# A change to a kernel

A Trainium2 kernel in raw Bass. Each change is traced through the code before it is run; then its result is given, and at the end why.

## The inputs

From the reference program:

~~~python
D_MODEL = 1024
BATCH = 1
SEQ = 256
DEPTH = 2
DEC_BATCH = 1
DEC_SEQ = 32
PAST_LEN = 256
CHUNK = 64
Q_BLOCK = 128
A_HEADS = 8
A_KV_HEADS = 2
A_HEAD_DIM = 64
IDX_HEADS = 8
IDX_DIM = 64
TOPK_MAX = 256
B_HEADS = 4
B_KEY_DIM = 128
B_VAL_DIM = 128
CONV_WIDTH = 4
D_FF = 2816
N_EXPERTS = 8
TOP_K = 2
D_FF_EXPERT = 3584
LN_EPS = 1e-5
RMS_EPS = 1e-6
DEEPNORM_ALPHA = (2 * DEPTH) ** 0.25
DEEPNORM_BETA = (8 * DEPTH) ** -0.25
A_Q = A_HEADS * A_HEAD_DIM
A_KV = A_KV_HEADS * A_HEAD_DIM
B_QK = B_HEADS * B_KEY_DIM
B_V = B_HEADS * B_VAL_DIM
B_CONV_CH = 2 * B_QK + B_V
SPLIT_WIDTHS = (A_Q, A_KV, A_KV, IDX_HEADS * IDX_DIM, IDX_DIM, IDX_HEADS,
                B_CONV_CH, B_HEADS, B_HEADS, B_V, 2 * D_MODEL)
SPLIT_POINTS = tuple(int(s) for s in np.cumsum(SPLIT_WIDTHS)[:-1])
D_IN = int(sum(SPLIT_WIDTHS))
N_DENSE = (DEPTH + 1) // 2
N_MOE = DEPTH // 2
ALIBI_SLOPES = tuple(2.0 ** (-8.0 * (h + 1) / A_HEADS) for h in range(A_HEADS))
~~~

The reference program's inputs, by name, type and shape:

~~~text
x_prompt: float32 [1, 256, 1024]
x_sample: float32 [1, 32, 1024]
cache_k: float32 [2, 1, 256, 2, 64]
cache_v: float32 [2, 1, 256, 2, 64]
cache_idx_k: float32 [2, 1, 256, 64]
state_conv: float32 [2, 1, 3, 1536]
state_gdn: float32 [2, 1, 4, 128, 128]
ln_in_g: float32 [1024]
ln_in_b: float32 [1024]
w_in: float32 [2, 1024, 5456]
conv_w: float32 [2, 4, 1536]
a_log: float32 [2, 4]
dt_bias: float32 [2, 4]
gnorm_g: float32 [2, 128]
w_oa: float32 [2, 512, 1024]
w_ob: float32 [2, 512, 1024]
w_out: float32 [2, 1024, 1024]
ln1_g: float32 [2, 1024]
ln1_b: float32 [2, 1024]
ln2_g: float32 [2, 1024]
ln2_b: float32 [2, 1024]
ffn_w1: float32 [1, 1024, 2816]
ffn_w3: float32 [1, 1024, 2816]
ffn_w2: float32 [1, 2816, 1024]
moe_router: float32 [1, 1024, 8]
moe_w1: float32 [1, 8, 1024, 3584]
moe_w3: float32 [1, 8, 1024, 3584]
moe_w2: float32 [1, 8, 3584, 1024]
~~~

## The kernel

This version passes the check below. Parts that the changes do not touch are left out, as marked.

~~~python
from contextlib import ExitStack
import concourse.bass as bass
from concourse import mybir
F32 = mybir.dt.float32
F32R = mybir.dt.float32r
I32 = mybir.dt.int32
U32 = mybir.dt.uint32
ALU = mybir.AluOpType
ACT = mybir.ActivationFunctionType
AX = mybir.AxisListType
P = 128
D = 1024
KD = D // P
SEQ, DEC, PAST = 256, 32, 256
T = SEQ + DEC
TILES = [(0, 128), (128, 128), (256, DEC)]
NT = len(TILES)
DEPTH = 2
CHUNK = 64
A_HEADS, A_KV, HD = 8, 2, 64
# ... lines 21 to 29 left out
O_KA = O_QA + A_HEADS * HD
O_VA = O_KA + A_KV * HD
O_QI = O_VA + A_KV * HD
O_KI = O_QI + IH * HD
O_WI = O_KI + HD
# ... lines 35 to 39 left out
K_CACHE = SEQ
K_SMP = SEQ + PAST
NK = SEQ + PAST + DEC
KEYS = [(0, SEQ), (0, SEQ), (K_CACHE, PAST + DEC)]
NSEL = [min(256, s // 4) for _, s in KEYS]
VT = [[0, 1], [0, 1], [2, 3, 4]]
CI = (CW - 1) + SEQ + (CW - 1) + DEC
CO = CI - (CW - 1)
C_SMP = SEQ + CW - 1
# ... lines 49 to 56 left out
def program(nc, A, OUT, upto=99):
    ctx = ExitStack()
    with ctx:
        def sb(name, shape, dt=F32):
            return ctx.enter_context(nc.sbuf_tensor(name, shape, dt))
        def sem(name):
            return ctx.enter_context(nc.semaphore(name))
        ps = [ctx.enter_context(nc.psum_tensor(f"ps{b}", [P, 512], F32)) for b in range(8)]
# ... lines 65 to 77 left out
        ident = sb("ident", [P, P])
# ... lines 79 to 85 left out
        before = sb("before", [P, P])
# ... lines 87 to 89 left out
        adm = sb("adm", [P, 2, SEQ])
# ... lines 91 to 100 left out
        cT, arena, zT, slopes, distr, identr, away, slopes4, identr4, itmp, _, oaT, obT = layout(
            ("cT", [P, CT, CO]), ("arena", [P, ARENA]), ("zT", [P, B_HEADS, T]),
            ("slopes", [P, A_HEADS, P], F32R),
# ... lines 104 to 106 left out
            ("pad", [P, OAB0 - CT * CO - B_HEADS * T - ARENA - A_HEADS * P - (2 * NT + 1) * (PAST + DEC) - 4 * P]), ("oaT", [P, 4, T]), ("obT", [P, 4, T]))
# ... lines 108 to 152 left out
        ar = Area()
        qaT = ar(4, SEQ)
        qaS = ar(4 * DEC)
        kT = ar(NK)
        kiT = ar(NK)
        qiT = ar(4, SEQ)
        qiS = ar(4 * DEC)
        wabT = ar(T)
        vtok = ar(5, A_KV * HD)
        cin = ar(CT, CI)
        vT = ar(T)
        ktok = ar(2, A_KV * HD)
        kitok = ar(2, 2 * HD)
        crow = ar(CCH)
        cw = ar(CT, 8)
        last = ar(CT, 6)
        SMAX = PAST + DEC
        RELU0 = ar.at
        relu01 = ar(2 * IH, SEQ)
        probT = arena[:, RELU0 + IH * SEQ:RELU0 + 2 * IH * SEQ]
        PROB0 = ar.at
        prob = ar(A_HEADS, SEQ)
        relu2 = arena[:, PROB0:PROB0 + 2 * SMAX].rearrange("p (a s) -> p a s", a=2)
        prob2 = relu2
# ... lines 177 to 183 stand in the diff
        rden = ar(NT, A_HEADS)
        wis = ar(NT, IH)
        STORED0 = ARENA - T - NT * (A_KV + 1) * HD
        assert ar.at <= STORED0, (ar.at, STORED0)
        ar.at = STORED0
        knew = ar(NT, A_KV * HD)
        inew = ar(NT, HD)
# ... lines 191 to 204 left out
        def project_units(l):
# ... lines 206 to 212 left out
            for k in (0, 4):
                v = slot(len(units), (4, 512)).rearrange("p k (c a x) -> p k c a x", a=2, x=HD)
                unit(*[(v[:, q, :, a, :], w[:, k + q, O_QA + 256 * a:O_QA + 256 * a + 256]
                        .rearrange("p (c x) -> p c x", x=HD)) for q in range(4) for a in range(2)])
# ... lines 217 to 225 left out
        def merge_units(l):
# ... lines 227 to 236 left out
            for j in range(4):
# ... lines 238 to 240 left out
                unit(*[(v[HD * a:HD * a + HD, 0:4, :], A["w_oa"][l][256 * a:256 * a + 256, c:c + 256].rearrange("(q d) n -> d q n", d=HD))
# ... lines 242 to 312 left out
        def split_high(act, n, experts=0):
# ... lines 314 to 318 left out
            nc.scalar.activation(wh[:, k % WS, :], ring[:, s:s + SLOT], ACT.Copy).then_inc(hi_ready, 1)
# ... lines 320 to 344 left out
        def pair_high(act, l, j):
            n = pair_unit(l, j)
            have(act, n)
            act.wait_ge(unit_used, n + 2 - RING)
            w, h, _ = pair_slots(l, j)
            nc.scalar.activation(h, w, ACT.Copy).then_inc(ph_ready, 1)
# ... lines 351 to 356 left out
        def pair_low(dve, l, j):
            dve.wait_ge(ph_ready, N_PAIR * l + j + 1)
            w, h, r = pair_slots(l, j)
            nc.vector.tensor_tensor(r, w, h.bitcast(F32), ALU.subtract).then_inc(pl_ready, 1)
# ... lines 361 to 364 left out
        def inputs_high(act, at, pairs):
            for j, (x, h, _) in enumerate(pairs):
                nc.scalar.activation(h, x, ACT.Copy).then_inc(x_high, 1)
# ... lines 368 to 393 left out
        with nc.Block() as block:
# ... lines 395 to 404 left out
            def _(pool):
                c = chain(pool, "pool")
                c.link(nc.gpsimd.memset(ident[:], 0.0))
                c.link(nc.gpsimd.affine_select(out=ident[:], in_=ident[:], compare_op=ALU.not_equal, fill=1.0, base=0,
# ... lines 409 to 416 left out
            def _(pe):
                pe.wait_ge(const_ready, 1)
                pe.wait_ge(ln_in, 160)
                nc.tensor.transpose(ps[0][:, 0:80], lnrow, ident[0:80, 0:80]).then_inc(ln_turned, 1)
# ... lines 421 to 428 left out
        def masks(pool):
# ... lines 430 to 445 left out
            for a in range(0, P, CHUNK):
                s = slice(a, a + CHUNK)
                c.link(nc.gpsimd.memset(cumU[s, s], 1.0))
                c.link(nc.gpsimd.memset(blk[s, s], 1.0))
            for i in range(2):
                for half in range(2):
                    k0 = (2 * i + half + 1) * CHUNK
                    if k0 < SEQ:
                        c.link(nc.gpsimd.memset(adm[half * CHUNK:half * CHUNK + CHUNK, i, k0:SEQ], NEG))
# ... lines 455 to 476 left out
            c(nc.gpsimd.tensor_copy(d16[0:CHUNK, CHUNK:P], ident[0:CHUNK, 0:CHUNK]))
            c.link(nc.gpsimd.tensor_copy(d16[CHUNK:P, CHUNK:P], ident[CHUNK:P, CHUNK:P]))
# ... lines 479 to 485 left out
        def norm(call, j, g_vec=None, b_vec=None, final=False):
            gb = gb_all
            with nc.Block() as block:
# ... lines 489 to 541 left out
                def _(pe):
                    idle_products(0 if final else 0)
                    for k in range(0 if final else KD):
                        for i, (t0, n) in enumerate(TILES):
                            if k == 0:
                                pe.wait_ge(hat_ready, i + 1)
                            ins = nc.tensor.transpose(ps[k][:, t0:t0 + P], resid[:, i, P * k:P * k + P], ident[:])
# ... lines 549 to 556 left out
        def idle_products(times):
            for _ in range(times):
                nc.tensor.matmul(ps[7][:], ident[:], ident[:].unsqueeze(1).to_broadcast([P, 4, P]), start=True, stop=True)
# ... lines 560 to 576 left out
        def moments(act, q):
# ... lines 578 to 580 left out
            nc.scalar.activation(mean, ps[S][:, 0:T], ACT.Copy, scale=1.0 / D).then_inc(nst_ready, 1)
# ... lines 582 to 625 left out
        def gates_out(act, l, q0, q1):
            for q in range(q0, q1):
# ... lines 628 to 635 left out
                if q % 2 == 0 and GATE_PAIR + q // 2 + 2 < N_PAIR:
                    pair_high(act, l, GATE_PAIR + q // 2 + 2)
# ... lines 638 to 641 left out
        it_done, it_read, pen_ready, away_ready = (sem("it_done"), sem("it_read"), sem("pen_ready"),
                                                   sem("away_ready"))
        wi_turned, wi_ready, twin_ready, wmix_ready = sem("wi_turned"), sem("wi_ready"), sem("twin_ready"), sem("wmix_ready")
        sum_done, sum_read = sem("sum_done"), sem("sum_read")
        prm_in, sm_dve, sm_act, g_ready = sem("prm_in"), sem("sm_dve"), sem("sm_act"), sem("g_ready")
        sq_ready, conv_stored = sem("sq_ready"), sem("conv_stored")
# ... lines 648 to 654 stand in the diff
        gtri = [arena[:, GTRI0 + H4 * BD * i:GTRI0 + H4 * BD * (i + 1)].rearrange("p (h t) -> p h t", h=H4) for i in range(NT)]
        sm = Area(dsm)
        prm = sm(2, H4)
        gn = sm(2)
        sp_ = sm(3, NT * H4).rearrange("p a (i h) -> p a i h", i=NT)
        lb, gv, nG, beta, eT, bE, vbf, kbGf, sq_, ssw, s2, rr = [sm(NT, H4) for _ in range(12)]
# ... lines 661 to 667 left out
        P_KI, P_QI, P_QA, P_KA, P_VA, P_CV, P_Z = 0, 1, 5, 9, 10, 11, 23
# ... lines 669 to 671 left out
        LG0 = [0, 4, 8]
        LGN = 10
# ... lines 674 to 676 left out
        def front(l):
            u0 = first["project", l]
            def turn_bank(k):
                return ps[3 + (k % 4 if k < 10 else k % 2)][:, :]
            def logit_bank(i, g):
                return ps[5 + (LG0[i] + g) % 2][:, :]
            def probT_view(ck, h0, h1):
                return probT[:, A_HEADS * P * ck + P * h0:A_HEADS * P * ck + P * h1]
            def probT2_view(ck, j):
                return probT[:, P * (2 * ck + j):P * (2 * ck + j) + P]
            def old_inputs(eng):
# ... lines 688 to 690 left out
                eng.dma_start(vtok[:, 2:4, :], A["cache_v"][l, 0].rearrange("(i p) g d -> p i (g d)", p=P)).then_inc(mix_in, 16)
                for a in range(2):
                    eng.dma_start(kitok[:, :, HD * a:HD * a + HD], A["cache_idx_k"][l, 0].rearrange("(i p) d -> p i d", p=P)
# ... lines 694 to 696 left out
            with nc.Block() as block:
                @block.sync
                def _(sp):
# ... lines 700 to 703 left out
                    for name, src, w in (("k", knew, 2 * HD), ("v", None, 2 * HD), ("idx_k", inew, HD)):
# ... lines 705 to 707 left out
                        main = vtok[:, 0:2, :] if src is None else src[:, 0:2, :]
                        tail = vtok[0:DEC, 4, :] if src is None else src[0:DEC, 2, :]
# ... lines 710 to 717 left out
                def _(pool):
# ... lines 719 to 723 left out
                    c.link(nc.gpsimd.tensor_copy(identr[:], ident[:]))
                    for h in range(A_HEADS):
                        c.link(nc.gpsimd.tensor_scalar(slopes[:, h, :], ident[:], 2.0 ** -(h + 1), None, ALU.mult))
                    for q in range(4):
                        c.link(nc.gpsimd.tensor_copy(identr4[0:DEC, DEC * q:DEC * q + DEC], ident[0:DEC, 0:DEC]))
                        for j in range(2):
                            c.link(nc.gpsimd.tensor_scalar(slopes4[0:DEC, j, DEC * q:DEC * q + DEC], ident[0:DEC, 0:DEC],
# ... lines 731 to 738 left out
                    for i, (t0, n) in enumerate(TILES):
                        nc.gpsimd.tensor_tensor(gtri[i][0:n, :, 0:n], cumU[0:n, 0:n].unsqueeze(1).to_broadcast([n, H4, n]),
                                                gv[0:n, i, :].unsqueeze(2).to_broadcast([n, H4, n]), ALU.mult)
                    keep(c, "pool")
                @block.tensor
                def _(pe):
# ... lines 745 to 784 left out
                    def conv_product(j):
                        split_product(P_CV + j, j // 2, j % 2)
# ... lines 787 to 793 left out
                    def indexer(i):
                        t0 = TILES[i][0]
                        for g in range(0, GROUPS[i], 2):
# ... lines 797 to 799 left out
                            for x in range(2):
                                for a in range(2):
                                    h = I_HEADS[2 * (g + a) + x]
                                    r = slice(HD * a, HD * a + HD)
                                    assert h % 2 == a
                                    ins = nc.tensor.matmul(turn_bank(k + a)[:, SEQ * x:SEQ * x + SEQ], qiT[r, h // 2, t0:t0 + P],
                                                           kiT[r, 0:SEQ], start=True, stop=True)
                                    if x == 1:
                                        ins.then_inc(it_done, 1)
                    def indexer_sample():
# ... lines 810 to 812 left out
                        for a in range(2):
                            r = slice(HD * a, HD * a + HD)
                            nc.tensor.matmul(turn_bank(k + a)[:, 0:SMAX], qiS[r, :], kiT[r, K_CACHE:NK], start=True, stop=True
                                             ).then_inc(it_done, 1)
                    def score_sample():
                        pe.wait_ge(wmix_ready, l + 1)
                        pe.wait_ge(it_read, l * NTURN + TURN0["I", 2] + 2)
                        for a in range(2):
                            ins = nc.tensor.matmul(ps[6][0:DEC, 0:SMAX], wmix[:, a, :], relu2[:, a, :], start=(a == 0), stop=(a == 1))
                        ins.then_inc(sum_done, 1)
                    def logits(i, g):
# ... lines 824 to 826 left out
                        q = LG0[i] + g
                        if q >= 2:
                            pe.wait_ge(exp_done, LGN * l + q)
                        for x in range(2):
                            cols = slice(SEQ * x, SEQ * x + SEQ)
                            for a in range(2):
                                h = L_HEADS[2 * (g + a) + x]
                                r = slice(HD * a, HD * a + HD)
                                assert h // 4 == a
                                nc.tensor.matmul(logit_bank(i, g + a)[:, cols], qaT[r, h % 4, t0:t0 + P], kT[r, 0:SEQ],
                                                 start=True, stop=False)
                            for a in range(2):
                                h = L_HEADS[2 * (g + a) + x]
                                b = logit_bank(i, g + a)[:, cols]
                                nc.tensor.matmul(b, slopes[:, h, :], distr[:, i, 0:SEQ], start=False, stop=False)
                                ins = nc.tensor.matmul(b, identr[:], away[:, i, 0:SEQ], start=False, stop=True)
                                if x == 1:
                                    ins.then_inc(lg_done, 1)
                    def logits_sample():
                        pe.wait_ge(away_ready, l * NT + 3)
                        pe.wait_ge(exp_done, LGN * l + LG0[2])
                        for j in range(2):
                            r = slice(HD * j, HD * j + HD)
                            nc.tensor.matmul(logit_bank(2, j)[:, 0:SMAX], qaS[r, :], kT[r, K_CACHE:NK], start=True, stop=False)
                        for j in range(2):
                            b = logit_bank(2, j)[:, 0:SMAX]
# ... lines 853 to 868 stand in the diff
                            for ck in ((0, 1), (2,))[g]:
                                kc = min(P, SMAX - P * ck)
                                for j in range(2):
                                    x = P * (2 * (ck % 2) + j)
                                    ins = nc.tensor.transpose(turn_bank(k)[0:kc, x:x + P], prob2[:, j, P * ck:P * ck + kc], ident[:])
                            ins.then_inc(it_done, 1)
                    def values(i):
# ... lines 876 to 903 stand in the diff
                    for k in range(KD):
                        if l:
                            pe.wait_ge(h_ready, KD + k + 1)
                        ins = rel.mm(ps[0][0:80, 0:T], sw[:, k, :], hT[:, k, :], start=(k == 0), stop=(k == KD - 1))
                    ins.then_inc(pj_done, 1)
# ... lines 909 to 911 left out
                    for i, (t0, n) in enumerate(TILES):
                        ins = nc.tensor.transpose(ps[5][0:n, 16 * i:16 * i + 16], wabT[HD:80, t0:t0 + n], ident[HD:80, HD:80])
                    ins.then_inc(wi_turned, 1)
                    pe.wait_ge(mix_in, 96 * (l + 1))
                    for j in range(CT):
                        ins = nc.tensor.transpose(ps[7][:, 8 * j:8 * j + 7], crow[0:7, P * j:P * j + P], ident[0:7, 0:7])
                    for i in range(2):
                        nc.tensor.transpose(ps[6][:, P * i:P * i + P], ktok[:, i, :], ident[:])
                    for i in range(2):
                        ins = nc.tensor.transpose(ps[6][:, 256 + P * i:256 + P * i + P], kitok[:, i, :], ident[:])
# ... lines 922 to 943 left out
                    conv_product(0)
# ... lines 945 to 947 left out
                    for i, (t0, n) in enumerate(TILES):
                        nc.tensor.transpose(ps[7][0:n, P * i:P * i + P], vT[:, t0:t0 + n], ident[:])
                    for i, (t0, n) in enumerate(TILES):
                        k0 = t0 if i < 2 else K_SMP
                        nc.tensor.transpose(ps[5][0:n, P * i:P * i + P], kT[:, k0:k0 + n], ident[:])
                    for i, (t0, n) in enumerate(TILES):
                        k0 = t0 if i < 2 else K_SMP
                        ins = nc.tensor.transpose(ps[6][0:n, HD * i:HD * i + HD], kiT[0:HD, k0:k0 + n], ident[0:HD, 0:HD])
                    ins.then_inc(new_turned, 1)
                    conv_product(1)
                    conv_product(2)
                    conv_product(3)
                    pe.wait_ge(new_evac, 3 * (l + 1))
                    pe.wait_ge(pen_ready, l + 1)
                    logits(0, 0)
# ... lines 963 to 986 stand in the diff
                        ins = nc.tensor.matmul(ps[6][0:8, 0:CO], sel[:, h, :], sq[:, h, :], start=(h == 0), stop=(h == 2 * H4 - 1))
                    ins.then_inc(sums_done, 1)
                    z_product(1)
                    pe.wait_ge(sums_read, l + 1)
                    for i, (t0, n) in enumerate(TILES):
                        ins = nc.tensor.transpose(ps[7][0:n, 8 * i:8 * i + 8], sst[0:8, CCOL[i]:CCOL[i] + n], ident[0:8, 0:8])
# ... lines 993 to 995 left out
                    for g in range(3):
                        for j in range(4):
                            ins = nc.tensor.transpose(ps[3 + g][0:6, P * j:P * j + P], last[:, 4 * g + j, :], ident[:])
# ... lines 999 to 1001 left out
                def _(act):
# ... lines 1003 to 1009 left out
                    def parted(dst, src, at, smp):
                        nc.scalar.activation(dst[:, at:at + SEQ], src[:, 0:SEQ], ACT.Copy)
                        return nc.scalar.activation(dst[:, smp:smp + DEC], src[:, SEQ:T], ACT.Copy)
                    def evac(m):
                        act.wait_ge(pj_done, N_CH * l + m + 1)
                        src = ps[m % 3][:, 0:T]
                        if m == P_KI:
                            parted(kiT[0:HD], src[0:HD], 0, K_SMP)
                            ins = nc.scalar.activation(wabT[HD:80, :], src[HD:80], ACT.Copy)
                        elif m < P_QA:
                            c = m - P_QI
                            nc.scalar.activation(qiT[:, c, :], src[:, 0:SEQ], ACT.Copy)
                            ins = nc.scalar.activation(qiS[:, DEC * c:DEC * c + DEC], src[:, SEQ:T], ACT.Copy)
                        elif m < P_KA:
                            c = m - P_QA
                            nc.scalar.activation(qaT[:, c, :], src[:, 0:SEQ], ACT.Copy, scale=HD ** -0.5)
                            ins = nc.scalar.activation(qaS[:, DEC * c:DEC * c + DEC], src[:, SEQ:T], ACT.Copy, scale=HD ** -0.5)
                        elif m == P_KA:
                            ins = parted(kT, src, 0, K_SMP)
                        elif m == P_VA:
                            ins = nc.scalar.activation(vT, src, ACT.Copy)
                        elif m < P_Z:
                            ins = parted(cin[:, m - P_CV, :], src, CW - 1, 2 * (CW - 1) + SEQ)
                        else:
                            ins = nc.scalar.activation(zT[:, m - P_Z, :], src, ACT.Silu)
                        ins.then_inc(pj_evac, 1)
# ... lines 1036 to 1042 left out
                    def relus(i):
                        for g in range(4):
                            k = TURN0["I", i] + g
                            act.wait_ge(it_done, l * NTURN + k + 1)
                            nc.scalar.activation(relu01[:, IH * i + 2 * g:IH * i + 2 * g + 2, :].rearrange("p h s -> p (h s)"),
                                                 turn_bank(k), ACT.Relu).then_inc(it_read, 1)
                    def relus_sample():
                        for a in range(2):
                            k = TURN0["I", 2] + a
                            act.wait_ge(it_done, l * NTURN + k + 1)
                            nc.scalar.activation(relu2[:, a, :], turn_bank(k)[:, 0:SMAX], ACT.Relu).then_inc(it_read, 1)
                    def exps(i, g0, g1):
                        for g in range(g0, g1):
                            act.wait_ge(mx_ready, LGN * l + LG0[i] + g + 1)
                            for x in range(2):
                                h = L_HEADS[2 * g + x]
                                ins = nc.scalar.activation(prob[:, h, 0:SEQ], logit_bank(i, g)[:, SEQ * x:SEQ * x + SEQ], ACT.Exp,
                                                           bias=nmx[:, i, h:h + 1], accum_out=den[:, i, h:h + 1])
                            ins.then_inc(exp_done, 1)
                    def exps_sample():
                        for j in range(2):
                            act.wait_ge(mx_ready, LGN * l + LG0[2] + j + 1)
                            nc.scalar.activation(prob2[:, j, :], logit_bank(2, j)[:, 0:SMAX], ACT.Exp, bias=nmx[:, 2, j:j + 1],
                                                 accum_out=den[:, 2, j:j + 1]).then_inc(exp_done, 1)
                    def turned(i):
# ... lines 1068 to 1074 stand in the diff
                            k = TURN0["T", 2] + g
                            act.wait_ge(it_done, l * NTURN + k + 1)
                            kc, w = (P, 4 * P) if g == 0 else (DEC, 2 * P)
                            nc.scalar.activation(probT[0:kc, 4 * P * g:4 * P * g + w], turn_bank(k)[0:kc, 0:w], ACT.Copy
# ... lines 1079 to 1085 stand in the diff
                        act.wait_ge(new_turned, l + 1)
                        nc.scalar.activation(vtok[:, 0:2, :], ps[7][:, 0:256].rearrange("p (i c) -> p i c", i=2), ACT.Copy)
                        nc.scalar.activation(vtok[0:DEC, 4, :], ps[7][0:DEC, 256:384], ACT.Copy).then_inc(new_evac, 1)
                        nc.scalar.activation(knew[:, 0:2, :], ps[5][:, 0:256].rearrange("p (i c) -> p i c", i=2), ACT.Copy)
                        nc.scalar.activation(knew[0:DEC, 2, :], ps[5][0:DEC, 256:384], ACT.Copy).then_inc(new_evac, 1)
                        nc.scalar.activation(inew[:, 0:2, :], ps[6][:, 0:128].rearrange("p (i c) -> p i c", i=2), ACT.Copy)
                        nc.scalar.activation(inew[0:DEC, 2, :], ps[6][0:DEC, 128:192], ACT.Copy).then_inc(new_evac, 1)
                    evac(P_KI)
                    evac(P_QI)
                    act.wait_ge(wi_turned, l + 1)
                    for i, (t0, n) in enumerate(TILES):
                        ins = nc.scalar.activation(wsm[0:n, i, :], ps[5][0:n, 16 * i:16 * i + 16], ACT.Copy)
                    ins.then_inc(wi_ready, 1)
                    nc.scalar.activation(hPh[:], hT[:], ACT.Copy).then_inc(hph_ready, 1)
                    evac(P_QI + 1)
# ... lines 1101 to 1109 left out
                    evac(P_QI + 2)
                    evac(P_QI + 3)
                    relus(0)
                    evac(P_QA)
                    relus(1)
                    evac(P_QA + 1)
                    relus_sample()
                    pair_high(act, l, 0)
                    evac(P_QA + 2)
                    evac(P_QA + 3)
                    evac(P_KA)
                    pair_high(act, l, 1)
                    evac(P_VA)
                    evac(P_CV)
                    news()
                    pair_high(act, l, 2)
                    evac(P_CV + 1)
                    evac(P_CV + 2)
                    pair_high(act, l, 3)
                    evac(P_CV + 3)
                    exps(0, 0, 2)
                    evac(P_CV + 4)
                    pair_high(act, l, 4)
                    exps(0, 2, 4)
                    evac(P_CV + 5)
                    turned(0)
# ... lines 1136 to 1158 stand in the diff
                    silu_square(6)
                    silu_square(7)
                    silu(8)
                    evac(P_Z)
                    pair_high(act, l, 8)
                    silu(9)
                    silu(10)
                    evac(P_Z + 1)
                    silu(11)
                    evac(P_Z + 2)
                    pair_high(act, l, 9)
                    evac(P_Z + 3)
                @block.vector
                def _(dve):
# ... lines 1173 to 1177 left out
                    for q in range(2):
                        a, b = slice(32 * q, 32 * q + 32), slice(HD + 32 * q, HD + 32 * q + 32)
                        nc.vector.tensor_copy(kiT[b, 0:SEQ], kiT[a, 0:SEQ])
# ... lines 1181 to 1185 left out
                    nc.vector.tensor_copy(cin[:, :, CW - 1 + SEQ:2 * (CW - 1) + SEQ], cwv[:, :, CW:CW + 3]).then_inc(pre_evac, 1)
# ... lines 1187 to 1189 left out
                    c.link(nc.vector.tensor_scalar(wis, wsm[:, :, 0:IH], HD ** -0.5, None, ALU.mult))
                    for q in range(4):
                        ins = nc.vector.tensor_tensor(wmix[DEC * q:DEC * q + DEC, :, :],
                                                      ident[0:DEC, 0:DEC].unsqueeze(1).to_broadcast([DEC, 2, DEC]),
                                                      wis[0:DEC, 2, 2 * q:2 * q + 2].unsqueeze(2).to_broadcast([DEC, 2, DEC]), ALU.mult)
# ... lines 1195 to 1253 left out
                    def maxima(i, g0, g1):
                        for g in range(g0, g1):
                            dve.wait_ge(lg_done, LGN * l + LG0[i] + g + 1)
                            h = L_HEADS[2 * g]
                            nc.vector.tensor_reduce(nmx[:, i, h:h + 2], logit_bank(i, g).rearrange("p (h s) -> p h s", h=2),
                                                    AX.X, ALU.max, negate=True).then_inc(mx_ready, 1)
                    def maxima_sample():
                        for j in range(2):
# ... lines 1262 to 1281 stand in the diff
                            tap = cw[:, j, a:a + 1]
                            src = cin[:, j, a:a + CO]
                            if a == 0:
                                c.link(nc.vector.tensor_scalar(cT[:, j, :], src, tap, None, ALU.mult))
                            else:
                                ins = nc.vector.scalar_tensor_tensor(out=cT[:, j, :], in0=src, scalar=tap, in1=cT[:, j, :],
# ... lines 1288 to 1292 left out
                        nc.vector.tensor_copy(last[:, j, 0:3], cin[:, j, SEQ:SEQ + 3])
                        return nc.vector.tensor_copy(last[:, j, 3:6], cin[:, j, CI - 3:CI])
                    choose(0)
                    pair_low(dve, l, 0)
                    dve.wait_ge(sum_done, l + 1)
                    nc.vector.tensor_copy(score2[0:DEC, :], ps[6][0:DEC, 0:SMAX]).then_inc(sum_read, 1)
                    choose(1)
                    pair_low(dve, l, 1)
                    choose(2)
                    pair_low(dve, l, 2)
# ... lines 1303 to 1326 stand in the diff
                        ins = conv(j)
                    ins.then_inc(last_ready, 1)
                    dve.wait_ge(sums_done, l + 1)
                    nc.vector.tensor_copy(sst[0:8, :], ps[6][0:8, 0:CO]).then_inc(sums_read, 1)
                    dve.wait_ge(sums_turned, l + 1)
# ... lines 1332 to 1335 left out
                    pair_low(dve, l, 8)
# ... lines 1337 to 1340 left out
        PREP = ["grow", "KK", "ktok", "MdT", "QKT", "MoT", "P2", "vtok", "P2T", "X1", "P4", "P4T", "X2", "P8", "X3", "X3T",
                "B", "BT", "Y1", "B2", "TT", "u", "wT"]
        BY_DVE = {"grow", "KK", "ktok", "QKT", "vtok", "X1", "X2", "X3", "Y1", "TT"}
# ... lines 1344 to 1382 left out
        FILL = {"grow": 8, "KK": 6, "ktok": 8, "MdT": 8, "QKT": 4, "MoT": 4, "P2": 2, "vtok": 2, "P2T": 2, "X1": 3, "P4": 2, "P4T": 2,
# ... lines 1384 to 1389 left out
        def delta(l):
# ... lines 1391 to 1407 left out
            def chunks(n):
                return [slice(a, a + min(n, CHUNK)) for a in range(0, n, CHUNK)]
            def v4(ap, n, w):
                return ap[0:n, 0:H4 * w].rearrange("p (h x) -> p h x", h=H4)
            def step_of(q):
                i, r0, s, ch = SEQS[q]
                n = min(CHUNK, TILES[i][1])
                other = slice(n, 2 * n) if r0 == 0 else slice(0, n)
                return i, n, slice(r0, r0 + n), other, slice(2 * r0, 2 * r0 + 2 * n), s, ch
# ... lines 1417 to 1421 left out
            with nc.Block() as block:
# ... lines 1423 to 1431 left out
                def _(pool):
# ... lines 1433 to 1436 left out
                    for i, (t0, n) in enumerate(TILES):
                        d = tl[i]
                        pool.wait_ge(n_ready, sb_ + i + 1)
                        G.tensor_tensor(d["Mo"][0:n], d["E"][0:n], off16[0:n, 0:min(n, CHUNK)].unsqueeze(1).to_broadcast([n, H4, min(n, CHUNK)]), ALU.mult
# ... lines 1441 to 1447 left out
                def _(pe):
# ... lines 1449 to 1456 left out
                    def turns(src):
                        def f(i, n, h, b):
                            for R in chunks(n):
                                ins = nc.tensor.matmul(v4(b, n, min(n, CHUNK))[R, h, :], tl[i][src][R, h, :], ident[R, R], start=True, stop=True)
# ... lines 1461 to 1470 left out
                    def deep(lhs, rhs):
                        def f(i, n, h, b):
                            for R in chunks(n):
                                c = slice(CCOL[i] + R.start, CCOL[i] + R.stop)
# ... lines 1475 to 1478 left out
                    def tok(c0):
                        def f(i, n, h, b):
                            return nc.tensor.transpose(v4(b, n, BD)[:, h, :], cT[:, c0 + h, CCOL[i]:CCOL[i] + n], ident[:])
# ... lines 1482 to 1490 left out
                    ROUND = {
# ... lines 1492 to 1498 left out
                        "vtok": (tok(2 * H4), []),
# ... lines 1500 to 1512 left out
                        "u": (mul("TT", "vb", BD), ["TT", "vtok"]),
# ... lines 1514 to 1608 left out
                    for k, i in enumerate((1, 2, 0)):
                        n = TILES[i][1]
                        rows_ = slice(0, n) if i < 2 else slice(n, 2 * n)
                        pe.wait_ge(on_ready, sb_ + k + 1)
                        for h in range(H4):
                            ins = nc.tensor.transpose(turned_out(i)[:, h, :], tl[i]["on"][rows_, h, :], ident[rows_, rows_])
                        ins.then_inc(ot_done, 1)
                @block.scalar
                def _(act):
# ... lines 1618 to 1642 left out
                    def copies(r, dst):
                        for i, (t0, n) in enumerate(TILES):
                            act.wait_ge(prep_done, at_round(r, i))
                            if r == "wT":
                                nq = min(n, CHUNK)
                                for a in range(n // nq):
                                    x = 3 * nq if a else 0
                                    ins = nc.scalar.activation(tl[i]["wq"][:, :, x:x + nq], w_bank(i, a), ACT.Copy, scale=-1.0)
                                ins.then_inc(prep_act, 1)
                            else:
                                nc.scalar.activation(tl[i][dst][0:n], v4(bank(r, i), n, BD if r == "u" else min(n, CHUNK)), ACT.Copy
# ... lines 1654 to 1658 left out
                    def o1(q):
                        i, n, R, Q, cols, s, ch = step_of(q)
                        act.wait_ge(ws_done, (NQ - 1) * l + (1, 0, 2, 3, 4)[q])
                        nc.scalar.activation(tl[i]["o"][Q], v4(a_bank(q), P, BD)[Q], ACT.Copy).then_inc(o1_ready, 1)
                    def squares(i, k):
                        n = TILES[i][1]
                        rows_ = slice(0, n) if i < 2 else slice(n, 2 * n)
# ... lines 1666 to 1693 left out
                def _(dve):
# ... lines 1695 to 1698 left out
                    def allh(m, R, c0=0):
                        q = min(R.stop - R.start, CHUNK)
                        return m[R, c0:c0 + q].unsqueeze(1).to_broadcast([R.stop - R.start, H4, q])
                    def scaled(dst, src, n, f):
                        return V.tensor_tensor(dst[0:n], v4(src, n, BD), f.unsqueeze(2).to_broadcast([n, H4, BD]), ALU.mult)
# ... lines 1704 to 1715 left out
                    pair_low(dve, l, 9)
# ... lines 1717 to 1725 left out
                    for i, (t0, n) in enumerate(TILES):
# ... lines 1727 to 1732 left out
                        V.tensor_tensor(d["Md"][0:n], d["E"][0:n], allh(d16, slice(0, n)), ALU.mult).then_inc(prep_dve, 1)
# ... lines 1734 to 1751 left out
                    for i, (t0, n) in enumerate(TILES):
                        d = tl[i]
                        dve.wait_ge(prep_act, evac_of("MoT", i)[1])
                        V.tensor_tensor(d["X"][0:n], d["MdT"][0:n], allh(d16, slice(0, n), CHUNK), ALU.add).then_inc(x_ready, 1)
                    pair_low_half(dve, l, 11, 0)
                    for i, (t0, n) in enumerate(TILES):
                        dve.wait_ge(prep_done, at_round("vtok", i))
                        scaled(tl[i]["vb"], bank("vtok", i), n, vbf[0:n, i, :]).then_inc(prep_dve, 1)
# ... lines 1760 to 1796 left out
                    def joined(i, k, q):
                        n = TILES[i][1]
                        rows_ = slice(0, n) if i < 2 else slice(n, 2 * n)
# ... lines 1800 to 1832 left out
                    for i in (1, 2, 0):
                        n = TILES[i][1]
                        rows_ = slice(0, n) if i < 2 else slice(n, 2 * n)
                        f = rr[rows_, i, :].unsqueeze(2).to_broadcast([n, H4, BD])
# ... lines 1837 to 1841 left out
        def merge(l):
# ... lines 1843 to 1845 left out
            with nc.Block() as block:
# ... lines 1847 to 1896 left out
                def _(act):
                    act.wait_ge(ob_ready, NT * (l + 1))
                    inputs_high(act, at + 1, merge_inputs[1:])
                    for j in range(N_MERGE):
# ... lines 1901 to 1906 left out
                        for c in range(2 if j < KD // 2 else 0):
# ... lines 1908 to 1910 left out
                            nc.scalar.activation(mTh[:, 2 * j + c, :], mo_[:, c, 0:T], ACT.Copy).then_inc(m_hi, 1)
# ... lines 1912 to 1956 left out
        def dense_mlp():
            n0 = first["mlp", 0]
            with nc.Block() as block:
# ... lines 1960 to 2027 left out
                def _(act):
# ... lines 2029 to 2031 left out
                    for u in range(N_FFN):
# ... lines 2033 to 2037 left out
                        for c in range(2):
# ... lines 2039 to 2044 left out
                            else:
                                act.wait_ge(g_full, m + 1)
                                nc.scalar.activation(gTh[:, m, :], gfull[:, c, :], ACT.Copy).then_inc(g_high, 1)
# ... lines 2048 to 2115 left out
        def moe():
            iu = flag
            with nc.Block() as block:
# ... lines 2119 to 2163 left out
                def turn_slots(pe, i):
                    pe.wait_ge(ohg_ready, i + 1)
                    pe.wait_ge(e_ready, EGRP * i + EGRP - 1)
                    for t in range(NT):
                        rel.mm(ps[7][0:CAP, P * t:P * t + P], ohg[:, t, :], ident[:], is_transpose=True, start=True, stop=True)
# ... lines 2169 to 2199 left out
                def expert_scalar(act, i, u, on):
# ... lines 2201 to 2210 left out
                    if q == 3 and 1 <= g <= EGRP:
                        act.wait_ge(e_turned, EGRP * i + g)
                        nc.scalar.activation(gEh[:, 4 * g - 4:4 * g, :], turned_view(g - 1), ACT.Copy).then_inc(e_high, 1)
# ... lines 2214 to 2221 left out
                def gathered(act, i, h, low):
# ... lines 2223 to 2226 left out
                    else:
                        act.wait_ge(ga_done, 4 * i + 2 * h + 2)
                        nc.scalar.activation(xgl[:, 4 * h:4 * h + 4, :], v, ACT.Copy).then_inc(xg_ready, 1)
# ... lines 2230 to 2366 left out
                def _(act):
# ... lines 2368 to 2370 left out
                    for c in range(2):
                        w = slice(512 * c, 512 * c + 512)
                        for i, (t0, n) in enumerate(TILES):
                            act.wait_ge(tk_turned, NT * c + i + 1)
                            nc.scalar.activation(htokh[0:n, i, w], ps[2 * i + c][0:n, :], ACT.Copy)
                            nc.scalar.activation(resid[0:n, i, w], ps[2 * i + c][0:n, :], ACT.Copy, scale=ALPHA).then_inc(tk_high, 1)
# ... lines 2377 to 2379 left out
                    for h in range(2):
# ... lines 2381 to 2383 left out
                        nc.scalar.activation(xgl[:, 4 * h:4 * h + 4, :], ps[2 + h][:, 0:4 * CAP].rearrange("p (k t) -> p k t", k=4),
                                             ACT.Copy).then_inc(xg_ready, 1)
# ... lines 2386 to 2520 left out
~~~

## The check

Each version is built for the chip and then run in the instruction-level simulator with its race detector on. The run must end, and the outputs must be finite and agree with the reference within bounds. A version can fail by a data race, a semaphore race, a deadlock, NaN or inf, wrong values, a read of memory that it has not written, or a refusal by the build. The simulator fills memory that was never written with NaN and refuses most reads of bytes that still belong to an earlier tile.

## Change 1, to the kernel above

~~~diff
--- before.py
+++ after.py
@@ -177,7 +177,6 @@
         score2 = ar(SMAX)
         wmix = ar(2, DEC)
         score = ar(SMAX)
-        orow = ar(A_HEADS * HD)
         top8 = ar(8)
         nmx = ar(NT, A_HEADS)
         den = ar(NT, A_HEADS)
@@ -648,7 +647,7 @@
         decay_done, decay_read, sums_done, sums_read, sums_turned = (sem("decay_done"), sem("decay_read"), sem("sums_done"),
                                                                      sem("sums_read"), sem("sums_turned"))
         lg_done, mx_ready, exp_done = sem("lg_done"), sem("mx_ready"), sem("exp_done")
-        v_done, orow_ready, o_turned, oa_ready = sem("v_done"), sem("orow_ready"), sem("o_turned"), sem("oa_ready")
+        v_done, share_ready, oa_ready = sem("v_done"), sem("share_ready"), sem("oa_ready")
         H4 = B_HEADS
         GTRI0 = RELU0
         sq = arena[:, 0:2 * H4 * CO].rearrange("p (h t) -> p h t", h=2 * H4)
@@ -853,16 +852,17 @@
                             nc.tensor.matmul(b, slopes4[0:DEC, j, :], distr[0:DEC, 2, :], start=False, stop=False)
                             nc.tensor.matmul(b, identr4[0:DEC, :], away[0:DEC, 2, :], start=False, stop=True).then_inc(lg_done, 1)
                     def turn(i):
-                        pe.wait_ge(exp_done, LGN * l + LG0[i] + 4)
                         for g in range(4):
                             k = TURN0["T", i] + g
-                            ck, h0 = g // 2, 4 * (g % 2)
+                            ck, h0 = g % 2, 4 * (g // 2)
+                            if ck == 0:
+                                pe.wait_ge(share_ready, 5 * l + 2 * i + g // 2 + 1)
                             it_room(k)
                             for q in range(4):
                                 ins = nc.tensor.transpose(turn_bank(k)[:, P * q:P * q + P], prob[:, h0 + q, P * ck:P * ck + P], ident[:])
                             ins.then_inc(it_done, 1)
                     def turn_sample():
-                        pe.wait_ge(exp_done, LGN * (l + 1))
+                        pe.wait_ge(share_ready, 5 * (l + 1))
                         for g in range(2):
                             k = TURN0["T", 2] + g
                             it_room(k)
@@ -876,28 +876,20 @@
                         pe.wait_ge(it_read, l * NTURN + TURN0["T", i] + 4)
                         if i:
                             pe.wait_ge(oa_ready, l * NT + i)
-                        for h in range(A_HEADS):
-                            for ck in range(2):
-                                ins = nc.tensor.matmul(ps[7][:, HD * h:HD * h + HD], probT_view(ck, h, h + 1),
-                                                       vtok[:, ck, HD * (h // 4):HD * (h // 4) + HD], start=(ck == 0), stop=(ck == 1))
+                        for ck in range(2):
+                            for j in range(2):
+                                r = slice(HD * j, HD * j + HD)
+                                ins = nc.tensor.matmul(ps[7][r, :], vtok[:, ck, r], probT_view(ck, 4 * j, 4 * j + 4), start=(ck == 0), stop=(ck == 1))
                         ins.then_inc(v_done, 1)
                     def values_sample():
                         pe.wait_ge(it_read, l * NTURN + TURN0["T", 2] + 2)
                         pe.wait_ge(oa_ready, l * NT + 2)
-                        for j in range(2):
-                            for ck in range(3):
-                                kc = min(P, SMAX - P * ck)
-                                ins = nc.tensor.matmul(ps[7][:, HD * j:HD * j + HD], probT2_view(ck, j)[0:kc],
-                                                       vtok[0:kc, 2 + ck, HD * j:HD * j + HD], start=(ck == 0), stop=(ck == 2))
+                        for ck in range(3):
+                            kc = min(P, SMAX - P * ck)
+                            for j in range(2):
+                                r = slice(HD * j, HD * j + HD)
+                                ins = nc.tensor.matmul(ps[7][r, 0:P], vtok[0:kc, 2 + ck, r], probT2_view(ck, j)[0:kc], start=(ck == 0), stop=(ck == 2))
                         ins.then_inc(v_done, 1)
-                    def turn_out(i):
-                        pe.wait_ge(orow_ready, l * NT + i + 1)
-                        for q in range(4):
-                            ins = nc.tensor.transpose(ps[7][:, P * q:P * q + P], orow[:, P * q:P * q + P], ident[:])
-                        ins.then_inc(o_turned, 1)
-                    def turn_out_sample():
-                        pe.wait_ge(orow_ready, l * NT + 3)
-                        nc.tensor.transpose(ps[7][:, 0:P], orow[:, 0:P], ident[:]).then_inc(o_turned, 1)
                     idle_products(5 if l else 0)
                     sw = slot(u0, (8, 80))
                     have(pe, u0)
@@ -963,24 +955,21 @@
                     conv_product(4)
                     logits(0, 2)
                     conv_product(5)
-                    turn(0)
                     logits(1, 0)
                     conv_product(6)
+                    turn(0)
+                    conv_product(7)
                     values(0)
                     logits(1, 2)
-                    conv_product(7)
-                    turn_out(0)
+                    conv_product(8)
+                    logits_sample()
+                    conv_product(9)
                     turn(1)
-                    logits_sample()
-                    conv_product(8)
+                    conv_product(10)
                     values(1)
-                    conv_product(9)
                     turn_sample()
-                    turn_out(1)
-                    conv_product(10)
+                    conv_product(11)
                     values_sample()
-                    conv_product(11)
-                    turn_out_sample()
                     z_product(0)
                     for h in range(2 * H4):
                         pe.wait_ge(sq_ready, 2 * H4 * l + h + 1)
@@ -1068,7 +1057,7 @@
                         for g in range(4):
                             k = TURN0["T", i] + g
                             act.wait_ge(it_done, l * NTURN + k + 1)
-                            nc.scalar.activation(probT_view(g // 2, 4 * (g % 2), 4 * (g % 2) + 4), turn_bank(k), ACT.Copy
+                            nc.scalar.activation(probT_view(g % 2, 4 * (g // 2), 4 * (g // 2) + 4), turn_bank(k), ACT.Copy
                                                  ).then_inc(it_read, 1)
                     def turned_sample():
                         for g in range(2):
@@ -1079,7 +1068,7 @@
                                                  ).then_inc(it_read, 1)
                     def outs(i):
                         t0, n = TILES[i]
-                        act.wait_ge(o_turned, l * NT + i + 1)
+                        act.wait_ge(v_done, l * NT + i + 1)
                         nc.scalar.activation(oaT[:, :, t0:t0 + n], ps[7][:, 0:4 * n].rearrange("p (c t) -> p c t", c=4), ACT.Copy
                                              ).then_inc(oa_ready, 1)
                     def news():
@@ -1136,23 +1125,23 @@
                     exps(1, 0, 2)
                     evac(P_CV + 6)
                     pair_high(act, l, 5)
-                    exps(1, 2, 4)
                     evac(P_CV + 7)
                     outs(0)
-                    turned(1)
+                    exps(1, 2, 4)
+                    evac(P_CV + 8)
+                    pair_high(act, l, 6)
                     exps_sample()
                     silu_square(0)
-                    evac(P_CV + 8)
                     silu_square(1)
+                    evac(P_CV + 9)
+                    turned(1)
                     silu_square(2)
-                    pair_high(act, l, 6)
-                    evac(P_CV + 9)
+                    evac(P_CV + 10)
+                    pair_high(act, l, 7)
+                    outs(1)
                     turned_sample()
-                    outs(1)
                     silu_square(3)
                     silu_square(4)
-                    evac(P_CV + 10)
-                    pair_high(act, l, 7)
                     evac(P_CV + 11)
                     outs(2)
                     silu_square(5)
@@ -1262,20 +1251,18 @@
                             dve.wait_ge(lg_done, LGN * l + LG0[2] + j + 1)
                             nc.vector.tensor_reduce(nmx[:, 2, j:j + 1], logit_bank(2, j)[:, 0:SMAX], AX.X, ALU.max, negate=True
                                                     ).then_inc(mx_ready, 1)
-                    def normalise(i):
-                        dve.wait_ge(v_done, l * NT + i + 1)
+                    def shares(i):
+                        dve.wait_ge(exp_done, LGN * l + LG0[i] + 4)
                         c.link(nc.vector.reciprocal(rden[:, i, :], den[:, i, :]))
-                        nc.vector.tensor_tensor(orow.rearrange("p (q j d) -> p j q d", q=4, j=2),
-                                                ps[7][:, :].rearrange("p (j q d) -> p j q d", j=2, q=4),
-                                                rden[:, i, :].rearrange("p (j q) -> p j q", j=2).unsqueeze(3)
-                                                .to_broadcast([P, 2, 4, HD]), ALU.mult).then_inc(orow_ready, 1)
-                    def normalise_sample():
-                        dve.wait_ge(v_done, l * NT + 3)
+                        for h in (0, 4):
+                            x = prob[:, h:h + 4, :]
+                            nc.vector.tensor_tensor(x, x, rden[:, i, h:h + 4].unsqueeze(2).to_broadcast([P, 4, SEQ]), ALU.mult
+                                                    ).then_inc(share_ready, 1)
+                    def shares_sample():
+                        dve.wait_ge(exp_done, LGN * (l + 1))
                         c.link(nc.vector.reciprocal(rden[:, 2, 0:2], den[:, 2, 0:2]))
-                        nc.vector.tensor_tensor(orow[:, 0:P].rearrange("p (j d) -> p j d", j=2),
-                                                ps[7][:, 0:P].rearrange("p (j d) -> p j d", j=2),
-                                                rden[:, 2, 0:2].unsqueeze(2).to_broadcast([P, 2, HD]), ALU.mult
-                                                ).then_inc(orow_ready, 1)
+                        nc.vector.tensor_tensor(prob2, prob2, rden[:, 2, 0:2].unsqueeze(2).to_broadcast([P, 2, SMAX]), ALU.mult
+                                                ).then_inc(share_ready, 1)
                     def conv(j):
                         dve.wait_ge(pj_evac, N_CH * l + P_CV + j + 1)
                         for a in range(CW):
@@ -1303,24 +1290,24 @@
                     maxima(0, 0, 2)
                     conv(0)
                     maxima(0, 2, 4)
+                    pair_low(dve, l, 3)
+                    shares(0)
+                    maxima(1, 0, 2)
                     conv(1)
-                    pair_low(dve, l, 3)
-                    maxima(1, 0, 2)
                     conv(2)
+                    pair_low(dve, l, 4)
+                    maxima(1, 2, 4)
                     conv(3)
-                    normalise(0)
-                    maxima(1, 2, 4)
-                    pair_low(dve, l, 4)
+                    shares(1)
+                    maxima_sample()
                     conv(4)
-                    maxima_sample()
+                    pair_low(dve, l, 5)
+                    shares_sample()
                     conv(5)
-                    pair_low(dve, l, 5)
                     conv(6)
-                    normalise(1)
                     conv(7)
                     pair_low(dve, l, 6)
                     conv(8)
-                    normalise_sample()
                     conv(9)
                     pair_low(dve, l, 7)
                     for j in range(10, CT):
~~~

### Trace

1. Hunks in order.
 - `orow = ar(A_HEADS * HD)` goes, so later arena areas move down 512 columns.
 - Semaphores `orow_ready` and `o_turned` go, and `share_ready` appears.
 - `turn(i)` visits (ck, h0) as (g%2, 4*(g//2)) and waits on `share_ready`; `turn_sample` waits for 5*(l+1).
 - `values` and `values_sample` use `vtok` as stationary and `probT` as moving, and write `ps[7][r, :]`. `turn_out` and its sample form go.
 - The PE sequence is reordered.
 - `turned(i)` uses the new index map. `outs` waits on `v_done`.
 - The ACT sequence is reordered: `exps_sample()` now stands before `turned(1)`, and `outs(1)` before `turned_sample()`.
 - `normalise` becomes `shares`, which scales `prob` or `prob2` in place. The DVE sequence is reordered.

2. Space and names. The arena shrinks by 2048 bytes per partition, so `assert ar.at <= STORED0` is easier to meet. No printed line still uses `orow`, `orow_ready` or `o_turned`. `prob` and `PROB0` are allocated before `score2`, so they do not move.

3. Are the new value matmuls legal and laid out correctly? For j=0, `vtok[:, ck, 0:64]` is [128, 64] and `probT_view(ck, 0, 4)` is [128, 512]. The output is `ps[7][0:64, :]`, 2 KiB per partition, exactly one bank. For j=1 the output starts at partition 64, a legal column tile. The result at partition 64j+d, column 128q+t, is head 4j+q. The old path put column 128q+64j+d of `orow` on partition 64j+d of block q, the same place. For the sample, `probT2_view(ck, j)` has columns 32q+t, and `outs(2)` reads `ps[7][:, 0:128]` as (c t) with n=32. These match too.

4. Two groups are open in bank 7, interleaved by ck. Does the second `start=True` clear the first group's bits? By the Trainium skill's PSUM page, `first_mm` clears only the quadrants it writes. j=0 writes quadrants 0 and 1, j=1 writes 2 and 3, so neither clears the other. All these matmuls read SBUF from partition 0 (kc=32 at sample ck=2 included), so they do not start in different row groups.

5. `share_ready` counts per layer. `shares(0)` gives 1 and 2, `shares(1)` 3 and 4, `shares_sample` 5. `turn(0)` waits 1 at g=0 and 2 at g=2, `turn(1)` waits 3 and 4, and the sample waits 5. In layer 1 these become 6 to 10. The DVE order is shares(0), shares(1), shares_sample, so each value has one meaning.

6. `turned(i)` for g=0..3 writes ck 0,1,0,1 with heads 0-3, 0-3, 4-7, 4-7, the same map as `turn`. `values(0)` waits for `it_read` at TURN0["T",0]+4, so all four pieces have landed.

7. `probT` reuse. `turned(1)` rewrites what `values(0)` read. On ACT, `outs(0)` waits `v_done` ≥ 1 earlier, which orders it. `turned_sample()` rewrites what `values(1)` read, and `outs(1)`, now placed first, waits `v_done` ≥ 2. `ps[7]` is protected by `pe.wait_ge(oa_ready, l * NT + i)` for i=1 and `l * NT + 2` for the sample.

8. `prob` between tiles 0 and 1. `exps(1, 0, 2)` overwrites heads of tile 0. It follows `turned(0)` on ACT, whose four waits on `it_done` cover every `prob` read of `turn(0)`. That pair is ordered.

9. `prob` between tile 1 and the sample. `prob = ar(A_HEADS, SEQ)` starts at PROB0. `relu2 = arena[:, PROB0:PROB0 + 2 * SMAX]` and `prob2 = relu2`. With SMAX=288, `prob2` takes columns 0 to 575 of `prob`: heads 0 and 1 whole, and 64 columns of head 2. Previously ACT ran `turned(1)` and then `exps_sample()`, so the `it_done` waits protected these bytes. The new order is `exps(1, 2, 4)`, `evac(P_CV + 8)`, `pair_high(act, l, 6)`, `exps_sample()`, two silu_squares, `evac(P_CV + 9)`, `turned(1)`. What now orders the sample's write after `turn(1)`?

10. Its explicit wait is `mx_ready` ≥ 10l+9. `maxima_sample` gives that after `lg_done` ≥ 10l+9, from `logits_sample`. DVE reaches `maxima_sample` after `shares(1)`, so that engine's rewrite of `prob` precedes `exps_sample`. On PE, however, the order is `logits_sample()`, `conv_product(9)`, `turn(1)`. The wait is met by an instruction issued before `turn(1)`, so it says nothing about the transposes of `turn(1)`.

11. Could a wait in the other direction order the pair? `turn(1)` g=0 waits `share_ready` ≥ 5l+3, raised by `shares(1)`, not by ACT's sample exponentials. The body of `it_room` is left out. `turn_bank` alternates banks 3 and 4 for k ≥ 10, so reuse of k=14 and 15 concerns reads of k=12 and 13, done in `turned(0)`. `evac(P_CV + 9)` waits for `conv_product(9)` but stands after `exps_sample`. The intervening `evac(P_CV + 8)` is satisfied before `logits_sample`. No printed wait places either access first.

12. Which bytes meet? `turn(1)` g=0 transposes `prob[:, 0+q, 0:128]`, q=0..3, and g=1 takes columns 128:256 of the same heads. `exps_sample` j=0 writes `prob` columns 0:288, j=1 writes 288:576. Heads 0 to 2 are read by PE while ACT may write them. If ACT is first, the transposes turn sample exponentials instead of tile-1 probabilities. `shares_sample` also rewrites `prob2` on DVE after `exp_done`, with no wait on `turn(1)`, so a second writer is unordered. Heads 4-7 lie outside the overlap.

13. Deadlock check. ACT's `exps_sample` needs DVE's `maxima_sample`, which needs `exp_done` 8 for `shares(1)` (given by `exps(1, 2, 4)` before it) and PE's `logits_sample`, which needs the same 8. `turn(1)` waits for `shares(1)`, and `turned(1)` follows. `turn_sample` needs `shares_sample`, behind `conv(4)` and `pair_low(dve, l, 5)`, whose inputs ACT makes earlier. No cycle shows. The wait inside the moved `pair_high(act, l, 6)` depends on `unit_used` increments in left-out lines.

14. `silu_square(0)` and `(1)` write `sq` at arena columns 0 to 581, inside `qaT`. They follow `exps(1, 2, 4)`, hence all `logits(1, ...)` reads. Not a conflict.

15. Weighing. Layout, counts and bank 7 hold up. The exposed place is the alias of `prob2` over `prob`: with `logits_sample()` now ahead of `turn(1)` on PE, moving `exps_sample()` ahead of `turned(1)` drops the only ordering left between PE's reads of heads 0-2 and ACT's overwrite. The missing edge exists on every schedule, so the race detector is expected to report it in the first layer, before any output comparison. Wrong values would be the later symptom.

Verdict before the run: it fails with a data race (chance of passing: 4 in 100).

### Result

The version failed with a data race.

~~~text
RaceCondition: Single-core race (core 0)
WRITE(arena) without proper synchronization with prior op READ(arena) which is PE instruction #485, but this WRITE is only synchronized with PE instructions through #458.
Prior Instruction I-932 :  PE Matmult wait:S[it_read]>=13 out=[dt.float32@ps3_set:[[512, 128], [1, 128]]] in=[dt.float32@ident_set:[[128, 128], [1, 128]], dt.float32@arena_set+14448:[[20000, 128], [1, 128]]] start_tensor_calc=True stop_tensor_calc=True is_transpose=True tile_size=(128, 128) tile_position=(0, 0) 
Current Instruction I-1328 : ACT Activation wait:S[mx_ready]>=9 out=[dt.float32@arena_set+14448:[[20000, 128], [1, 288]], dt.float32@arena_set+17184:[[20000, 128], [1, 1]]] in=[dt.float32@ps5_set:[[512, 128], [1, 288]], dt.float32@arena_set+17160:[[20000, 128], [1, 1]], 1, 0] func=ActivationFunctionType.Exp  update:S[exp_done]++1
~~~

## Trying a fix

Steps 9 to 12 found it. I-1328 is `exps_sample` j=0, whose `mx_ready`>=9 covers PE only through #458; I-932, PE #485, is a `turn(1)` transpose behind `it_read`>=13. The repair puts `exps_sample()` after `turned(1)`, whose `it_done` waits cover both sample writers, `shares_sample` included.

~~~diff
--- before.py
+++ after.py
@@ -1131,9 +1131,9 @@
                     evac(P_CV + 8)
                     pair_high(act, l, 6)
-                    exps_sample()
                     silu_square(0)
                     silu_square(1)
                     evac(P_CV + 9)
                     turned(1)
+                    exps_sample()
                     silu_square(2)
                     evac(P_CV + 10)
~~~

`turned(1)` waits until all four groups of `turn(1)` are done, so ACT's write and DVE's later rescale follow every transpose. No count changes. `turn(1)`, `conv_product(10)` and `values(1)` need nothing from the sample exponentials, and the call stays ahead of `pair_high(act, l, 7)` and `silu_square(3)`, so no cycle appears. The risk is a second fault hidden behind the first, in the interleaved groups of bank 7 or in left-out waits. Chance of passing: 85 in 100.

The patched version passed the check.

The run confirms that no race or deadlock is left in the simulator; the patched version was not run on a chip. The patch cures the fault. It gives up the early place of `exps_sample()`, and with it the overlap of the sample exponentials with `turn(1)`. The line `prob2 = relu2` is another place to mend. The forecast's claim about what `conv_product(10)` needs rests partly on left-out lines.

## Why change 1 failed

The rule that decides the case is that when two engines touch the same bytes and at least one of them writes, a semaphore wait, direct or through other engines, has to order the two accesses. It comes from the race report, and the Trainium skill's architecture overview also says that engines synchronise only through semaphores and that unsynced access to the same memory is a real hazard. Before the change, `turned(1)` stood ahead of `exps_sample()` on ACT and protected the aliased heads. A chip could transpose sample values in place of tile 1's; the damage depends on timing and was not run.

The trace in hindsight. The forecast of a data race was right, and steps 9 to 12 decided it. Two loose statements bear on nothing: `ARENA` is unchanged, so only the space used before `STORED0` shrinks (step 2), and `knew` and `inew`, placed from `STORED0`, do not move down (step 1). Step 11 rested on the left-out body of `it_room`; the wait and bank printed in the message fit its reading that k=14 waits only for the read of k=12. Step 13 left the `unit_used` increments open; the patched version moves one ACT call and its run ended, so no deadlock lies there. Step 12's second writer, `shares_sample`, was a real fault too, which the message does not name. In the patched version it is ordered as well: it waits for `exp_done` from `exps_sample()`, which now follows `turned(1)`.

To carry over. When a producer is moved earlier on its engine, list every buffer that shares bytes with its output, and check that its remaining waits still order it after the accesses of those bytes by other engines that it has to follow. Check the later writers that its completion releases, too.
